# A change to a kernel

A Trainium2 kernel in raw Bass. Each change is traced through the code before it is run; then its result is given, and at the end why.

## The inputs

From the reference program:

~~~python
D_MODEL = 1024
BATCH = 1
SEQ = 256
DEPTH = 2
HEAD_DIM = 64
N_MIX_HEADS = D_MODEL // HEAD_DIM
CONV_WIDTH = D_MODEL // 4
CONV_GROUPS = CONV_WIDTH // HEAD_DIM
RET_HEADS = (N_MIX_HEADS - CONV_GROUPS) // 2
MOBA_HEADS = N_MIX_HEADS - CONV_GROUPS - RET_HEADS
RET_WIDTH = RET_HEADS * HEAD_DIM
MOBA_WIDTH = MOBA_HEADS * HEAD_DIM
IN_COLS = 4 * RET_WIDTH + 3 * MOBA_WIDTH + 3 * CONV_WIDTH
CONV_K = 3
RET_CHUNK = 128
MOBA_BLOCK = 256
MOBA_TOPK = 3
MOBA_Q_CHUNK = 16
REL_BUCKETS = 32
REL_MAX_DIST = 128
ROPE_BASE = 10000.0
D_FF = 256 * ((8 * D_MODEL // 3 + 255) // 256)
DN_ALPHA = (2.0 * DEPTH) ** 0.25
DN_BETA = (8.0 * DEPTH) ** -0.25
LN_EPS = 1e-5
F32 = jnp.float32
CTX_LEN = 256
GRID_W = 64
N_Q_HEADS = 8
N_KV_HEADS = 2
GQA_GROUP = N_Q_HEADS // N_KV_HEADS
Q_WIDTH = N_Q_HEADS * HEAD_DIM
KV_WIDTH = N_KV_HEADS * HEAD_DIM
CONV_WIDTH_2 = D_MODEL - Q_WIDTH
CONV_KERNEL = 31
IN_COLS_2 = Q_WIDTH + 2 * KV_WIDTH + 2 * CONV_WIDTH_2
Q_BLOCK = 128
def setup_inputs(seed=0):
    out = dict(first_inputs(seed))
    for name, value in second_inputs(seed + 1).items():
        if name != "x":
            out[name + "_2"] = value
    return out
def setup_inputs(seed=0):
    import zlib
    import numpy as np
    out = dict(_drawn_inputs(seed))
    spreads = {}
    factors = {'rel_bias': 3.522,
     'q_gain_2': 8.0,
     'k_gain_2': 8.0,
     'conv_b_2': 3.861,
     'ln_g_2': 4.602,
     'ln_b_2': 5.14,
     'beta_attn_2': 5.265,
     'beta_conv_2': 5.383,
     'final_g_2': 2.825}
    for name, (base, spread) in spreads.items():
        noise = np.random.default_rng([zlib.crc32(name.encode()), seed]).standard_normal(out[name].shape)
        drawn = base * np.exp(spread * noise) if base else spread * noise
        out[name] = __import__('jax').numpy.asarray(drawn.astype(out[name].dtype))
    for name, factor in factors.items():
        out[name] = (out[name] * factor).astype(out[name].dtype)
    return out
~~~

## The kernel

This version passes the check below. Parts that the changes do not touch are left out, as marked.

~~~python
from collections import namedtuple
from contextlib import ExitStack
import concourse.bass as bass
import numpy as np
from concourse import mybir
F32 = mybir.dt.float32
I32 = mybir.dt.int32
U32 = mybir.dt.uint32
ALU = mybir.AluOpType
ACT = mybir.ActivationFunctionType
AX = mybir.AxisListType.X
P = 128
D = 1024
# ... lines 14 to 16 left out
L = 2
# ... lines 18 to 34 left out
EH, EK, TOPK = 8, 128, 16
PICKS = EH * TOPK
WORDS = 6
N_EXP = EK * EK
LOW = -3.0e38
RING = 8
BESIDE = RING + TT
(SLOT_ROWS, SLOT_G, SLOT_PROJ, SLOT_KV, SLOT_W0B, SLOT_W1B, SLOT_W0A, SLOT_W1A,
 SLOT_W2A, SLOT_W2B, SLOT_W3A, SLOT_W3B) = range(12)
SLOT_FROM_TO = [(0, 72), (0, 76), (0, 76), (0, 76), (0, 256), (0, 256), (24, 256), (24, 256), (76, 256), (76, 256), (76, 256), (76, 256)]
SLOTS_OF_CHUNK = [(SLOT_W0A, SLOT_W0B), (SLOT_W1A,), (SLOT_W2A, SLOT_W2B), (SLOT_W3A, SLOT_W3B)]
PLACES = 8
Fetch = namedtuple("Fetch", ["slot", "place", "turn", "follows", "first"])
def ring_plan(n_rows):
    last, of_row, turns, in_place = [-1] * len(SLOT_FROM_TO), [], [0] * PLACES, [-1] * PLACES
    for n in range(n_rows):
        slot = min((i for i, (a, b) in enumerate(SLOT_FROM_TO) if a <= n < b), key=lambda i: (last[i], i))
        place = slot % PLACES
        of_row.append(Fetch(slot, place, turns[place], in_place[place], last[slot] < 0))
        last[slot] = in_place[place] = n
        turns[place] += 1
    return of_row, turns, last
ROW_AT, TURNS_TAKEN, LAST_USE = ring_plan(256)
NSCALE = 4
TAP_HEADS = 12
def taps_at(i):
# ... lines 61 to 66 stand in the diff
WCOL = 4096
MODS_N, MODP, MODW = 6, 4, D // 4
MOD_SETUP, MOD_BESIDE = 2, 6
# ... lines 70 to 72 left out
PAIRED = sum((a1 - a0) * nb for a0, a1, nb in PAIRED_ROWS)
# ... lines 74 to 77 left out
PER_LAYER = ("inputs_loaded rows_loaded late_rows_loaded stored groups_done dve_step silu_ready gates_loaded stat_ready "
             "root_ready norm_ready xT_ready cols_ready proj_ready conv_in_ready rot_ready qkT_ready max_ready probs_ready "
# ... lines 80 to 86 left out
        self.n, self.at = 0, {}
    def mark(self, *name):
        self.n += 1
        self.at[name] = self.n
# ... lines 91 to 93 left out
class Banks:
    def __init__(self, pe, banks):
        self.pe, self.banks, self.i, self.read_out = pe, banks, 0, {}
    def take(self, sem, value):
        b = self.banks[self.i % len(self.banks)]
        self.i += 1
        self.hold(b, sem, value)
# ... lines 101 to 108 left out
    def hold(self, b, sem, value):
        if b in self.read_out:
            self.pe.wait_ge(*self.read_out[b])
        self.read_out[b] = (sem, value)
# ... lines 113 to 126 left out
def program(nc, A, out):
    with ExitStack() as ctx:
        named = {}
        def sem(name):
            return ctx.enter_context(nc.semaphore(name))
        def sbuf(name, shape, dt=F32, at=None):
            named[name] = named.get(name, 0) + 1
            name += f"_{named[name]}" if named[name] > 1 else ""
            return (at or ctx).enter_context(nc.sbuf_tensor(name, shape, dt))
        mod_stored = [sem(f"mod_stored{i}") for i in range(2)]
        row_landed = [sem(f"row_landed{i}") for i in range(BESIDE)]
        pair_landed = [sem(f"pair_landed{i}") for i in range(PLACES)]
        first_loaded = [sem(f"first_loaded{i}") for i in range(WS)]
        raw_loaded = sem("raw_loaded")
        small_loaded = sem("small_loaded")
        gains_loaded = sem("gains_loaded")
        x_loaded = sem("x_loaded")
        cleared = sem("cleared")
        consts_loaded = sem("consts_loaded")
        mod_read = sem("mod_read")
        mod_loaded = [sem(f"mod_loaded{i}") for i in range(3)]
        mod_bias_loaded = sem("mod_bias_loaded")
        keys_loaded = sem("keys_loaded")
        up_loaded = [sem(f"up_loaded{i}") for i in range(UPS)]
        down_loaded = [sem(f"down_loaded{i}") for i in range(2)]
        left_used = sem("left_used")
# ... lines 153 to 159 stand in the diff
            return Signals(weights_loaded=[sem(f"weights_loaded{i}_{which}") for i in range(WS)],
                           **{name: sem(f"{name}_{which}") for name in PER_LAYER})
# ... lines 162 to 178 left out
        X = sbuf("X", [P, TT, D])
# ... lines 180 to 182 left out
        ROWS = sbuf("ROWS", [P, RING, D])
        H = sbuf("H", [P, TT, D])
        ACC = sbuf("ACC", [P, TT, D])
        PROD = sbuf("PROD", [P, D])
# ... lines 187 to 193 left out
        XF = X[:].rearrange("p t d -> p (t d)")
        MODB = XF[0:1, 0:D]
        MODS = XF[:, D:D + 2 * MODW].rearrange("p (i n) -> p i n", i=2)
        COEF = sbuf("COEF", [P, TT, PICKS])
        BASE = sbuf("BASE", [P, 1])
        IDXV = [COEF[:, 1, :].bitcast(I32), sbuf("IDXV", [P, PICKS], I32)[:]]
        KV = sbuf("KV", [P, 2 * D])
# ... lines 201 to 204 left out
        x_dram = A["x"].rearrange("o (t p) d -> p (o t) d", p=P)
        ctx_dram = A["ctx_2"].rearrange("o (t p) d -> p (o t) d", p=P)
        out_dram = out.rearrange("o (t p) d -> p (o t) d", p=P)
        one_by_one = A["peer_uv_2"].rearrange("l n (c d) -> (l n c) d", c=2)
        in_pairs = A["peer_uv_2"].rearrange("l n e -> (l n) e")
        def wview(name, l, o, n):
            return A[name][:, D * o:D * (o + n)].rearrange("l (p k n) -> l p k n", p=P, k=DK)[l]
# ... lines 212 to 215 left out
            def link(ins):
                ins.then_inc(s.dve_step, 1)
                dve.wait_ge(s.dve_step, count.next())
# ... lines 219 to 253 left out
        def small_rows(sp, l):
            sp.dma_start(COLR[0:TAPS2, :], A["conv_w_2"][l]).then_inc(small_loaded, 16)
            for i, name in enumerate(("conv_b_2", "beta_attn_2", "beta_conv_2")):
                sp.dma_start(COLR[TAPS2 + i:TAPS2 + i + 1, :], A[name].rearrange("(o l) n -> l o n", o=1)[l]).then_inc(small_loaded, 16)
            for i, name in enumerate(("q_gain_2", "k_gain_2")):
                sp.dma_start(GAIN[:, i, :], A[name].rearrange("(o l) n -> l o n", o=1)[l].to_broadcast([P, HD])).then_inc(gains_loaded, 16)
            for i, name in enumerate(("ln_g_2", "ln_b_2")):
                sp.dma_start(LNR[:, i, :], A[name].rearrange("(o l) n -> l o n", o=1)[l].to_broadcast([P, CW2])).then_inc(gains_loaded, 16)
        def raw_load(sp, l):
            sp.dma_start(RAW[0:3 * FT, :], A["ffn_conv_w"].rearrange("l k (f p) -> l (k f) p", p=P)[l]).then_inc(raw_loaded, 16)
            sp.dma_start(RAW[3 * FT:3 * FT + 6, :], A["conv_w"].rearrange("l k (f p) -> l (k f) p", p=P)[l]).then_inc(raw_loaded, 16)
        def pair_slot(n):
            slot = ROW_AT[n].slot
            if slot < SLOT_W0B:
                return B["EARLY"][slot]
            i, half = {SLOT_W0B: (0, 1), SLOT_W1B: (1, 1), SLOT_W0A: (0, 0), SLOT_W1A: (1, 0),
                       SLOT_W2A: (2, 0), SLOT_W2B: (2, 1), SLOT_W3A: (3, 0), SLOT_W3B: (3, 1)}[slot]
# ... lines 271 to 278 left out
        def beside_slot(l, n):
            i = (l * 2 * PICKS + n) % BESIDE
            return ROWS[:, i, :] if i < RING else ACC[:, i - RING, :]
# ... lines 282 to 298 stand in the diff
        def mod_piece(g, j):
            if MOD_HOME[g] in PIECES:
                return PIECES[MOD_HOME[g]][j].rearrange("p (k n) -> p k n", k=DK)
# ... lines 302 to 310 left out
        def mod_src(g):
            l, i = divmod(g, MODS_N)
            n = P * D * D // P
            return A["w_mod_2"][l, i * n:(i + 1) * n].rearrange("(p j k n) -> p j k n", p=P, j=MODP, k=DK)
# ... lines 315 to 322 left out
        def mod_bias(sp, g):
            l, i = divmod(g, MODS_N)
            sp.dma_start(mod_bias_row(g), A["b_mod_2"][l:l + 1, i * D:(i + 1) * D]).then_inc(mod_bias_loaded, 16)
        def mod_pe(pe, s, banks, groups, g):
            pe.wait_ge(mod_landed(g), 16 * sum(MODP if MOD_HOME[i] in PIECES else 1 for i in range(g + 1) if mod_landed(i) is mod_landed(g)))
# ... lines 328 to 358 left out
        def stream_buffers(ph, latent):
            B = {}
            B["KTC"] = KV[:, 0:L * KVH * S].rearrange("p (l h s) -> p l h s", l=L, h=KVH)
            B["VC"] = KV[:, L * KVH * S:KV_WORDS].rearrange("p (l t n) -> p l t n", l=L, t=TT)
            B["QR"] = sbuf("QR", [P, TT, QW + 2 * KVW], at=ph)
            B["T1"] = PROD[:, 0:TT * 320].rearrange("p (t n) -> p t n", t=TT)
            B["QKT"] = sbuf("QKT", [P, 2 * D], at=ph)
            B["QT"] = B["QKT"][:, 0:D].rearrange("p (k s) -> p k s", k=QH // 2)
            B["KT"] = B["QKT"][:, D:2 * D].rearrange("p (h s) -> p h s", h=KVH)
            B["V"] = sbuf("V", [P, 2 * TT, KVW], at=ph)
            if latent:
                B["SCALE"] = sbuf("SCALE", [P, NSCALE, P], at=ph)
            B["SUM"] = sbuf("SUM", [P, 2, TT * QH], at=ph)
            B["NMAX"] = sbuf("NMAX", [P, TT * QH], at=ph)
            B["BN"] = sbuf("BN", [P, TT, 8], at=ph)
            B["TV"] = sbuf("TV", [P, 2 * EH, TOPK], at=ph)
            B["PROJ2"] = sbuf("PROJ2", [P, 2 * D if latent else TT * QKV2], at=ph)
            B["PROJ"] = B["PROJ2"][:, 0:TT * QKV2].rearrange("p (t n) -> p t n", t=TT)
            B["COLC"] = sbuf("COLC", [P, CW2 // P, TAPS2 + 3], at=ph)
            B["MODC"] = sbuf("MODC", [P, 16], at=ph)
            B["ROW"] = [ACC[:, 0, :], ACC[:, 1, :], sbuf("ROW", [P, D], at=ph)[:]]
            AR = ROWS[:].rearrange("p k d -> p (k d)")
# ... lines 381 to 428 left out
        def stream_pe_in(pe, s, banks, groups, B, beside=None, first=0, turned=0):
# ... lines 430 to 451 left out
            pe.wait_ge(s.rot_ready, 1)
# ... lines 453 to 540 left out
        def peer_pe(pe, s, banks, groups, B, heads, first=0):
# ... lines 542 to 581 left out
        def latent_mixer_pe(pe, s, banks, groups, B, first):
# ... lines 583 to 631 left out
            def product(name, t, c, sem, value):
# ... lines 633 to 636 left out
                b = banks.take(sem, value)
# ... lines 638 to 708 left out
        def stream_sp(sp, s, groups, B, l, who, beside=None, first=0, left=False, before=None):
# ... lines 710 to 715 left out
            def gates():
                for i in range(3):
                    sp.dma_start(B["ROW"][i], m[:, (2 + i) * D:(3 + i) * D].to_broadcast([P, D])).then_inc(s.gates_loaded, 16)
# ... lines 719 to 723 left out
            else:
                before()
                gates()
                if left:
                    sp.wait_ge(left_used, LEFT)
                    sp.dma_start(cs_dram[L - 1], H[:, 0, :]).then_inc(s.stored, 16)
                for c in range(4, 8):
                    last = {4: ("proj", 0, 1), 5: ("proj", 1, 1), 6: ("u", 3), 7: ("u", 7)}[c]
                    sp.wait_ge(s.groups_done, groups.of(*last))
                    late_chunk(c)
            sp.wait_ge(s.rot_ready, 1)
            for c in range(2):
                sp.dma_start(B["KEYS"].rearrange("p (h c d) -> p h c d", h=EH, c=2)[:, :, c, :],
                             A["peer_keys_2"][l][:, c].rearrange("h k d -> k h d")).then_inc(s.late_rows_loaded, 16)
# ... lines 738 to 757 left out
        def stream_act_in(act, s, groups, B, nk, beside=None, left=False, turned=0, rooted=0):
# ... lines 759 to 765 left out
            for j in range(8):
# ... lines 767 to 769 left out
                if left and j == 0:
                    act.wait_ge(left_used, 2)
# ... lines 772 to 864 left out
        def latent_mixer_act(act, s, groups, B, left):
# ... lines 866 to 911 left out
            if left:
# ... lines 913 to 923 left out
            for b in (2, 3):
                act.wait_ge(*groups.at["left", b])
# ... lines 926 to 959 left out
        def stream_pool(pool, s, groups, B, left=False):
            if left:
                for i in range(LEFT):
# ... lines 963 to 969 stand in the diff
            for k in range(TAPS2):
# ... lines 971 to 976 stand in the diff
                ins.then_inc(s.stat_ready, 1)
                cur["stat"] += 1
# ... lines 979 to 1010 left out
            stream_dve_norm(dve, s, norms, B, SRC, t)
        def left_sums(dve, i0, i1):
# ... lines 1013 to 1019 stand in the diff
            statistic, inverse, inverse_root, sum_squares = norms
            for t in range(TT):
                if t >= turned:
                    stream_dve_head(dve, s, norms, groups, B, SRC, t)
            if left:
                left_sums(dve, LEFT_SECOND, LEFT)
# ... lines 1026 to 1034 left out
            link(nc.vector.tensor_tensor(q, q, r[:, 0:TT * 10].rearrange("p (t h o) -> p t h o", t=TT, o=1).to_broadcast([P, TT, 10, HD]), ALU.mult))
            for i, (a, b) in enumerate(((0, 8), (8, 10))):
                gain = GAIN[:, i:i + 1, :].rearrange("p (t h) d -> p t h d", t=1)
                ins = nc.vector.tensor_tensor(q[:, :, a:b, :], q[:, :, a:b, :], gain.to_broadcast([P, TT, b - a, HD]), ALU.mult)
            link(ins)
            kdst = B["QR"][:, :, QW:].rearrange("p t (h c d) -> p t h c d", h=KVH, c=2)
            if latent:
                cos, sin = angles(C_COS2), angles(C_SIN2)
                for a, b in ((0, 8), (8, 10)):
# ... lines 1044 to 1048 left out
                    cb, sb_ = cos.to_broadcast([P, TT, n, 32]), sin.to_broadcast([P, TT, n, 32])
# ... lines 1050 to 1066 left out
            if latent:
                for h in range(KVH):
                    nc.vector.tensor_copy(B["KT"][:, h, 0:S], B["KTC"][:].rearrange("p l h s -> p (l h) s")[:, bass.ds(l * KVH + h, 1), :].rearrange("p o s -> p (o s)"))
                link(nc.vector.tensor_copy(B["V"][:, 0:TT, :], B["VC"][:].rearrange("p l t n -> p l (t n)")[:, bass.ds(l, 1), :].rearrange("p o n -> p (o n)").rearrange("p (t n) -> p t n", t=TT)))
            dve.sem_inc(s.rot_ready, 1)
# ... lines 1072 to 1088 left out
        def context_mixer_dve(dve, s, link, norms, groups, B, SRC):
# ... lines 1090 to 1092 left out
            def conv_norm(step):
# ... lines 1094 to 1104 left out
                else:
                    dve.wait_ge(s.conv_read, TT)
                    link(nc.vector.tensor_tensor(B["Y"], B["Y"], LNR[:, 0:1, :].to_broadcast([P, TT, CW2]), ALU.mult))
                    nc.vector.tensor_tensor(B["Y"], B["Y"], LNR[:, 1:2, :].to_broadcast([P, TT, CW2]), ALU.add).then_inc(s.act_in_ready, 1)
# ... lines 1109 to 1239 left out
        def search_for(dve, s, link, B, heads, latent, silus):
# ... lines 1241 to 1265 left out
            def packed(n, h0, h1, picks):
                tf, jf, ei, shift = B["TF"][:, 2 * h0:2 * h1, :], B["JF"][:, :, picks], B["EI"][:, 0:2, picks], B["J"][:, :, picks]
                word = B["TI"][:, 2 * h0:2 * h1, 0:WORDS].bitcast(F32)
                last = TOPK - 2 * WORDS
# ... lines 1270 to 1355 left out
        with ExitStack() as ph:
# ... lines 1357 to 1359 left out
            AR = ROWS[:].rearrange("p k d -> p (k d)")
# ... lines 1361 to 1409 left out
            def setup_sp(sp):
                s = layers[0]
                sp.dma_start(SCR[0:8, :], A["c_2"].rearrange("o (k p) -> (o k) p", p=P)).then_inc(s.inputs_loaded, 16)
                sp.dma_start(SCR[8:16, :], A["c_ctx_2"].rearrange("(k p) -> k p", p=P)).then_inc(s.inputs_loaded, 16)
                sp.dma_start(C[:], A["consts"]).then_inc(consts_loaded, 16)
                for g in range(MOD_SETUP):
                    mod_bias(sp, g)
                sp.dma_start(CX[:], ctx_dram).then_inc(ctx_loaded, 16)
# ... lines 1418 to 1425 left out
            def setup_act(act):
                s, groups = layers[0], of_setup
                act.dma_start(REL[0:REL_BUCKETS, :], A["rel_bias"]).then_inc(s.rows_loaded, 16)
                act.dma_start(BUCK, A["buckets"]).then_inc(s.rows_loaded, 16)
# ... lines 1430 to 1474 left out
            def context_pe(pe):
# ... lines 1476 to 1481 left out
                def beside(banks, i):
                    mod_pe(pe, s, banks, groups, MOD_SETUP + i)
                stream_pe_in(pe, s, banks, groups, BC, beside, first=1, turned=TT)
                context_mixer_pe(pe, s, banks, groups, BC, beside)
# ... lines 1486 to 1489 left out
            def context_sp(sp):
                s, groups = layers[1], of_context
                setup_sp(sp)
                def beside(late_chunk, gates):
# ... lines 1494 to 1509 left out
                stream_sp(sp, s, groups, BC, 0, 1, beside, first=1)
# ... lines 1511 to 1521 left out
                mod_bias(sp, 6)
                mod_load(sp, 7)
                sp.wait_ge(s.groups_done, groups.of("pq", TT - 1, 1))
                mod_load(sp, 8)
                mod_stored_to(sp, 5)
                sp.dma_start(X[:], x_dram).then_inc(x_loaded, 16)
                sp.wait_ge(s.groups_done, groups.of("ps", TT - 1, 1, 1))
                sp.wait_ge(layers[0].stored, 16)
                bias_sp(sp)
                sp.wait_ge(s.groups_done, groups.of("mod", 6))
                mod_bias(sp, 7)
                mod_load(sp, 9)
# ... lines 1534 to 1551 left out
            def context_act(act):
                s, groups = layers[1], of_context
                def beside(i):
                    mod_act(act, s, groups, MOD_SETUP + i)
                setup_act(act)
                stream_act_in(act, s, groups, BC, S, beside, rooted=TT)
                act.wait_ge(consts_loaded, 16)
                context_mixer_act(act, s, groups, BC, beside)
# ... lines 1560 to 1566 left out
            def context_dve(dve):
# ... lines 1568 to 1570 left out
                dve.wait_ge(ctx_loaded, 16)
# ... lines 1572 to 1593 left out
        with ExitStack() as ph:
            PROJ = sbuf("PROJ1", [P, TT, QKV1], at=ph)
            DEC = sbuf("DEC", [P, RET_H, 3 * P], at=ph)
            BIAS = G[:].rearrange("p (h n) -> p h n", h=MOBA_H)
            PP = sbuf("PP", [P, 4 * 3 * P], at=ph)
            CF = sbuf("CF", [P, 6 * S], at=ph)
            COLS = sbuf("COLS", [P, 3 * FT + 6], at=ph)
            ALPHAI = sbuf("ALPHAI", [P, P], at=ph)
            NM = sbuf("NM1", [P, 2 * MOBA_H], at=ph)
            SUM = sbuf("SUM1", [P, 2, 2 * MOBA_H], at=ph)
            BN = sbuf("BN1", [P, TT, 14], at=ph)
# ... lines 1605 to 1622 left out
            def ups_before(l, slot):
                return l * len(range(slot, PAIRS, UPS))
# ... lines 1625 to 1629 left out
            PROJ_CH = [(o, min(512, QKV1 - o)) for o in range(0, QKV1, 512)]
            CONV_CH = [(QKV1, 512), (QKV1 + 512, 256)]
            IN_CH = PROJ_CH + CONV_CH
# ... lines 1633 to 1639 stand in the diff
            of_first = [Groups() for _ in range(L)]
            def first_pe(pe):
                for l in range(L):
                    s, groups = layers[l], of_first[l]
                    banks = Banks(pe, [0, 1, 2, 3])
                    if l == 0:
                        pe.wait_ge(cleared, 1)
                        pe.wait_ge(layers[1].act_out_ready, 1 + TT)
                        pe.wait_ge(layers[1].weights_spread, TT)
                        pe.wait_ge(x_loaded, 16)
                    else:
                        pe.wait_ge(cleared, 2)
                    pe.wait_ge(raw_loaded, 16 * 2 * (l + 1))
                    b = banks.take(s.cols_ready, 1)
                    nc.tensor.transpose(PS[:, b, 0:3 * FT + 6], RAW[:], ident[0:3 * FT + 6, 0:3 * FT + 6]).then_inc(
                        s.groups_done, groups.mark("cols"))
                    for i, (c, t) in enumerate(PROJ_ORDER):
                        n = PROJ_CH[c][1]
                        if i in TURNS:
# ... lines 1659 to 1661 left out
                            for j in range(2):
                                b = banks.take(s.xT_ready, u * 2 + j + 1)
                                for k in range(4):
                                    o = (4 * j + k) * P
                                    ins = nc.tensor.transpose(PS[:, b, k * P:(k + 1) * P], X[:, u, o:o + P], ident)
# ... lines 1667 to 1688 left out
                    pe.wait_ge(s.rot_ready, 1)
# ... lines 1690 to 1752 left out
                    for t in range(TT):
# ... lines 1754 to 1761 left out
                        if t == 1:
                            pe.wait_ge(beside_used, 2 * PICKS * l + EARLY + TURNED + (RET_H + MOBA_H) * PER_HEAD + LATE)
# ... lines 1764 to 1795 left out
            def first_sp(sp):
                for l in range(L):
# ... lines 1798 to 1808 left out
                    last = [("proj", c, 1) for c in range(NPC)]
                    if l == 0:
                        sp.dma_start(DEC[:].rearrange("p h n -> p (h n)"), A["decay"]).then_inc(tables_loaded, 16)
                        sp.dma_start(G[:], bias_dram).then_inc(tables_loaded, 16)
                    for c in range(4, 10):
                        sp.wait_ge(s.groups_done, groups.of(*last[c - 4]))
# ... lines 1815 to 1856 left out
                    if l == 0:
                        sp.wait_ge(beside_used, 2 * PICKS)
                        sp.dma_start(cs_dram[l], PROD[:]).then_inc(s.stored, 16)
            def first_act(act):
# ... lines 1861 to 1872 left out
                for l in range(L):
# ... lines 1874 to 1892 left out
                    act.wait_ge(s.rot_ready, 1)
# ... lines 1894 to 1925 left out
                    for i in range(PAIRS):
                        if i == len(DOTS) - 1:
                            act.wait_ge(beside_used, 2 * PICKS * l + PICKS)
# ... lines 1929 to 1937 left out
            def first_dve(dve):
# ... lines 1939 to 1941 left out
                for l in range(L):
# ... lines 1943 to 1948 left out
                    taken = {"dots": 0, "sums": 0}
                    def dots(n, h):
                        for m in range(taken["dots"], taken["dots"] + n):
                            beside_in(dve, l, m)
                            nc.vector.tensor_tensor_reduce(beside_slot(l, m), beside_slot(l, m), h, 1.0, 0.0, ALU.mult, ALU.add,
                                                           DOT[:, 0, m:m + 1]).then_inc(beside_used, 1)
                        taken["dots"] += n
                    def sums(n):
                        for m in range(taken["sums"], taken["sums"] + n):
                            slot, coef, total = beside_slot(l, PICKS + m), COEF[:, 0, m:m + 1], H[:, 0, :] if l else PROD[:]
                            beside_in(dve, l, PICKS + m)
                            if m == 0:
                                nc.vector.tensor_scalar(total, slot, coef, None, ALU.mult).then_inc(beside_used, 1)
                            else:
                                dve.wait_ge(beside_used, 2 * PICKS * l + PICKS + m)
                                nc.vector.scalar_tensor_tensor(total, slot, coef, total, ALU.mult, ALU.add).then_inc(beside_used, 1)
                        taken["sums"] += n
# ... lines 1966 to 1978 left out
                    ins.then_inc(s.rot_ready, 1)
                    dots(TURNED, in_psum)
                    dve.wait_ge(s.conv_in_ready, 6)
                    dve.wait_ge(s.rot_ready, 1)
# ... lines 1983 to 1993 left out
                    if l == 0:
                        dve.wait_ge(tables_loaded, 32)
# ... lines 1996 to 2046 left out
                    def norm(t, halves, i, rows):
# ... lines 2048 to 2053 left out
                        for n in range(2):
                            ins = nc.vector.tensor_scalar(X[:, t, n * 512:(n + 1) * 512], halves(n), BN[:, t, 12:13],
# ... lines 2056 to 2058 left out
                        link(nc.vector.tensor_tensor(X[:, t, :], X[:, t, :], PROJ[:, 0, rows:rows + D], ALU.mult))
                        nc.vector.tensor_tensor(X[:, t, :], X[:, t, :], PROJ[:, 1, rows:rows + D], ALU.add).then_inc(s.h_ready, 1)
                    dve.wait_ge(s.late_rows_loaded, 32)
                    for t in range(TT):
                        for c in range(2):
                            dve.wait_ge(s.groups_done, groups.of("mix", c, t))
                            cols = slice(c * 512, (c + 1) * 512)
                            nc.vector.scalar_tensor_tensor(X[:, t, cols], X[:, t, cols], ALPHA, PS[:, groups.at["mix", c, t, "bank"], :],
                                                           ALU.mult, ALU.add).then_inc(s.mix_read, 1)
                        dve.wait_ge(s.mix_read, 2 * t + 2)
                        norm(t, lambda n: X[:, t, n * 512:(n + 1) * 512], 1 + t, 0)
                    dve.wait_ge(s.catT_ready, 4)
                    nc.vector.memset(APAD[:, :, :, 0:2], 0.0).then_inc(s.conv_done, 1)
                    def rows_beside(i):
                        if i < len(DOTS):
                            dots(DOTS[i], H[:, l, :])
                        else:
                            if i == len(DOTS):
                                dve.wait_ge(s.gelu_ready, 1)
                                link(nc.vector.tensor_tensor(COEF[:, 0, :], DOT[:, 0, :], WGT[:, l, :], ALU.mult))
                            sums(SUMS[l][i - len(DOTS)])
# ... lines 2080 to 2101 left out
                    for i in range(PAIRS):
                        hidden(i, i % 2)
                    sums(BEHIND)
# ... lines 2105 to 2111 stand in the diff
                        norm(t, lambda n: PS[:, 4 + 2 * t + n, :], 3 + t, D)
                        if t == 0 and l + 1 < L:
                            dve.wait_ge(cleared, 2)
                            columns(l + 1)
                        if l + 1 == L:
# ... lines 2117 to 2123 stand in the diff
                            pool.wait_ge(layers[1].groups_done, of_context.of("mod", L * MODS_N - 1))
                            clear_layer(pool, 0)
                        if l == 0 and n in (0, 2):
                            pool.wait_ge(layers[1].picks_ready, 1 + n // 2)
                        if l == 0 and n == RING:
# ... lines 2129 to 2134 left out
                        if l * 2 * PICKS + n >= BESIDE:
                            pool.wait_ge(beside_used, l * 2 * PICKS + n - BESIDE + 1)
                        index = IDX[:, l, :] if n < PICKS else IDXV[l]
                        nc.gpsimd.indirect_dma_start(
                            beside_slot(l, n), None, one_by_one, bass.IndirectOffsetOnAxis(index[:, n % PICKS:n % PICKS + 1], 0),
                        ).then_inc(row_landed[(l * 2 * PICKS + n) % BESIDE], 16)
        AR = ROWS[:].rearrange("p k d -> p (k d)")
        KX = AR[:, 0:2 * D].rearrange("p (t d) -> p t d", t=TT)
        KS = AR[:, 2 * D:4 * D].rearrange("p (t d) -> p t d", t=TT)
# ... lines 2144 to 2152 left out
        def keys_pe_rows(pe, s, banks, groups):
            pe.wait_ge(s.norm_ready, 2 * TT)
            transposes(pe, s, banks, groups, "kxT", lambda t, k: KS[:, t, k * P:(k + 1) * P], DK, s.xT_ready, 8)
# ... lines 2156 to 2162 left out
        def keys_pe_turn(pe, s, banks, groups):
            pe.wait_ge(s.rot_ready, 2)
            transposes(pe, s, banks, groups, "kT", lambda t, k: KD[:, t, k].rearrange("p c d -> p (c d)"), KVH, s.qkT_ready, 3)
        def keys_sp(sp, s, B):
            sp.wait_ge(s.picks_ready, TT * EH)
            sp.wait_ge(s.stored, 16)
            for dst, src in ((KX, cx_dram.rearrange("p (t d) -> p t d", t=TT)), (KS, cs_dram.rearrange("t p d -> p t d")),
                             (KGATE, mod_dram[0, 1:2, 5 * D:6 * D].to_broadcast([P, D])),
                             (GAIN[:, 1, :], A["k_gain_2"][1:2, :].to_broadcast([P, HD])),
# ... lines 2172 to 2187 left out
            act.wait_ge(s.groups_done, groups.of("kT", 0))
            nc.scalar.copy(B["KTC"][:, 1], PS[:, groups.at["kT", 0, "bank"], :].rearrange("p (k s) -> p k s", k=KVH)).then_inc(s.qkT_ready, 1)
        def keys_dve(dve, s, link, groups, B, statistic, inverse, step):
# ... lines 2191 to 2196 stand in the diff
                    ins = nc.vector.tensor_tensor_reduce(PROD[:], KX[:, t, :], KX[:, t, :], 1.0, 0.0, ALU.mult, ALU.add, st[:, 0, t:t + 1])
                    if t == 0:
                        link(ins)
                statistic(ins)
            elif step == 1:
                r = inverse(8, TT)
                for t in range(TT):
                    nc.vector.tensor_scalar(KS[:, t, :], KX[:, t, :], r[:, t:t + 1], None, ALU.mult).then_inc(s.norm_ready, 1)
# ... lines 2205 to 2214 left out
            else:
                r = inverse(9, TT * KVH)
                link(nc.vector.tensor_tensor(k4, k4, r[:, 0:4].rearrange("p (t h o) -> p t h o", t=TT, o=1).to_broadcast([P, TT, KVH, HD]), ALU.mult))
                for c in range(2):
                    ins = nc.vector.tensor_tensor(KD[:, :, :, c, :], k4, GAIN[:, 1:2, :].rearrange("p (t o) d -> p t o d", t=1).to_broadcast([P, TT, KVH, HD]), ALU.mult)
                ins.then_inc(s.rot_ready, 1)
# ... lines 2221 to 2228 left out
        def group_of(g):
            return 0 if g < TOPK else 1 if g < 2 * TOPK else g // (2 * TOPK) + 1
# ... lines 2231 to 2237 stand in the diff
                    s, groups = layers[l], of_layer[l]
                    if l == 0:
# ... lines 2240 to 2283 left out
            def latent_sp(sp):
                for l in range(L):
# ... lines 2286 to 2292 stand in the diff
                    stream_sp(sp, s, groups, B, l, 0, first=1, left=l == 0, before=before)
                    sp.wait_ge(s.h_ready, TT)
                    sp.dma_start(B["ROW"][2], mod_dram[l][0:1, 5 * D:6 * D].to_broadcast([P, D])).then_inc(s.rows_loaded, 16)
                    if l == 0:
                        keys_sp(sp, s, B)
                    if l + 1 < L:
                        sp.wait_ge(s.rot_ready, 2)
                        small_load(sp, l + 1, 0)
                        pair_in(sp, l, TT * PICKS - 1)
# ... lines 2302 to 2308 stand in the diff
                sp.wait_ge(out_stored, 16 * TT)
            def latent_act_head(act):
                act.wait_ge(cleared, 3)
                stream_act_head(act, layers[0], of_layer[0], B, 0)
            def latent_act(act):
                for l in range(L):
                    s, groups = layers[l], of_layer[l]
                    stream_act_in(act, s, groups, B, 2 * S, left=l == 0, turned=1)
# ... lines 2317 to 2321 left out
                    for n in range(TT * PICKS):
# ... lines 2323 to 2349 left out
                        nc.scalar.activation(COEF[:, t, one], DOT[:, t, one], ACT.Copy, scale=WGT[:, t, one]).then_inc(s.coef_ready, 1)
# ... lines 2351 to 2353 left out
                        nc.scalar.activation(SCALE[:, n % NSCALE, :], ident, ACT.Copy, scale=COEF[:, t, one]).then_inc(s.scale_ready, 1)
                root(act, layers[L - 1], 1, 9, 1.0 / D, 1)
            links, norms = [], []
            def latent_dve_head(dve, t):
# ... lines 2358 to 2362 left out
                stream_dve_stat(dve, norms[0], X, t)
# ... lines 2364 to 2366 left out
                    left_sums(dve, LEFT_FIRST, LEFT_SECOND)
                stream_dve_norm(dve, layers[0], norms[0], B, X, t)
            def latent_dve(dve):
# ... lines 2370 to 2376 stand in the diff
                    statistic, inverse = norms[l][0:2]
                    stream_dve_in(dve, s, link, norms[l], groups, B, X, l, True, 1 + l, left=l == 0, turned=TT - l)
                    within, later = latent_mixer_dve(dve, s, link, norms[l], groups, B, X)
# ... lines 2380 to 2383 left out
                    def onto_stream(t):
                        dve.wait_ge(s.rows_loaded, 16)
                        sums = PS[:, SUMS2[t]:SUMS2[t] + 2, :].rearrange("p n d -> p (n d)")
                        dve.wait_ge(s.scaled_rows_used, (t + 1) * PICKS)
                        link(nc.vector.tensor_tensor(ACC[:, t, :], sums, B["ROW"][2], ALU.mult))
                        nc.vector.tensor_tensor(X[:, t, :], X[:, t, :], ACC[:, t, :], ALU.add).then_inc(s.sums_added, 1)
# ... lines 2390 to 2393 left out
                    for n in range(TT * PICKS):
# ... lines 2395 to 2410 left out
                        if l + 1 == L and n == FINAL_STAT:
                            stream_dve_stat(dve, norms[l], X, 0)
                        if l + 1 == L and n == FINAL_NORM:
                            final(0)
                        if l + 1 < L and n == NEXT_STAT:
                            dve.wait_ge(cleared, 4)
                            stream_dve_stat(dve, norms[l + 1], X, 0)
                        if l + 1 < L and n == NEXT_NORM:
                            stream_dve_norm(dve, layers[l + 1], norms[l + 1], B, X, 0)
# ... lines 2420 to 2424 left out
                stream_dve_stat(dve, norms[L - 1], X, 1)
                final(1)
            def latent_pool(pool):
                for l in range(L):
                    s, groups = layers[l], of_layer[l]
                    stream_pool(pool, s, groups, B, left=l == 0)
                    free = {SLOT_ROWS: [(s.conv_ready, 2)], SLOT_G: [(s.rot_ready, 1), (s.act_in_ready, TT)],
                            SLOT_PROJ: [(s.rot_ready, 1), (s.groups_done, groups.of("keys", 1))], SLOT_KV: [(s.rot_ready, 1)],
# ... lines 2433 to 2436 left out
                    for n in range(TT * PICKS):
# ... lines 2438 to 2445 left out
                        if fetch.first:
                            for which, count in free[fetch.slot]:
                                pool.wait_ge(which, count)
                        nc.gpsimd.indirect_dma_start(
                            pair_slot(n), None, in_pairs, bass.IndirectOffsetOnAxis(IDX[:, t, m:m + 1], 0),
# ... lines 2451 to 2547 left out
~~~

## The check

Each version is built for the chip and then run in the instruction-level simulator with its race detector on. The run must end, and the outputs must be finite and agree with the reference within bounds. A version can fail by a data race, a semaphore race, a deadlock, NaN or inf, wrong values, a read of memory that it has not written, or a refusal by the build. The simulator fills memory that was never written with NaN and refuses most reads of bytes that still belong to an earlier tile.

## Change 1, to the kernel above

~~~diff
--- before.py
+++ after.py
@@ -61,6 +61,11 @@
     return range(TAPS2 * i // TAP_HEADS, TAPS2 * (i + 1) // TAP_HEADS)
 LEFT = 26
 LEFT_FIRST, LEFT_SECOND = 5, 8
+POOLED, POOLED_SLOTS = 14, 3
+BESIDE_ROWS = L * 2 * PICKS - LEFT - POOLED
+def left_slot(i):
+    return i if i < RING else 2 + (i - RING) % (RING - 2)
+ROWS_LANDED = [len(range(i, BESIDE_ROWS, BESIDE)) + sum(left_slot(j) == i for j in range(LEFT)) for i in range(BESIDE)]
 FOUND = [(0, 0, 1), (0, 1, 2)] + [(t, 2 * q, 2 * q + 2) for t in range(TT) for q in range(4) if t + q]
 UPS = 3
 WS = 4
@@ -153,7 +158,7 @@
         beside_used = sem("beside_used")
         ctx_loaded = sem("ctx_loaded")
         tables_loaded = sem("tables_loaded")
-        final_loaded = sem("final_loaded")
+        pooled = sem("pooled")
         final_ready = sem("final_ready")
         out_stored = sem("out_stored")
         def layer_signals(which):
@@ -282,17 +287,39 @@
         def beside_in(engine, l, n):
             n += l * 2 * PICKS
             engine.wait_ge(row_landed[n % BESIDE], 16 * (n // BESIDE + 1))
-        def left_slot(i):
-            return i if i < RING else 2 + (i - RING) % (RING - 2)
         def left_in(engine, i):
             slot = left_slot(i)
-            beside = (L * 2 * PICKS - LEFT - 1 - slot) // BESIDE + 1
+            beside = (BESIDE_ROWS - 1 - slot) // BESIDE + 1
             engine.wait_ge(row_landed[slot], 16 * (beside + (1 if i < RING else 2 + (i - RING) // (RING - 2))))
         def left_fetch(i):
             m = PICKS - LEFT + i
             nc.gpsimd.indirect_dma_start(
                 ROWS[:, left_slot(i), :], None, one_by_one, bass.IndirectOffsetOnAxis(IDXV[L - 1][:, m:m + 1], 0),
             ).then_inc(row_landed[left_slot(i)], 16)
+        def pooled_row(B, j):
+            return (KV[:, 0:D], KV[:, D:2 * D], B["PROJ2"][:, D:2 * D])[j % POOLED_SLOTS]
+        def pooled_fetch(B, j):
+            m = PICKS - LEFT - POOLED + j
+            nc.gpsimd.indirect_dma_start(
+                pooled_row(B, j), None, one_by_one, bass.IndirectOffsetOnAxis(IDXV[L - 1][:, m:m + 1], 0),
+            ).then_inc(row_landed[j % POOLED_SLOTS], 16)
+        def pooled_sums(pool, s, B):
+            total = B["FG"][:]
+            pool.wait_ge(s.rot_ready, 1)
+            for j in range(POOLED_SLOTS - 1):
+                pooled_fetch(B, j)
+            for j in range(POOLED):
+                if j:
+                    pool.wait_ge(pooled, j)
+                if j + POOLED_SLOTS - 1 < POOLED:
+                    pooled_fetch(B, j + POOLED_SLOTS - 1)
+                slot, m = j % POOLED_SLOTS, PICKS - LEFT - POOLED + j
+                pool.wait_ge(row_landed[slot], 16 * (ROWS_LANDED[slot] + j // POOLED_SLOTS + 1))
+                coef = COEF[:, 0, m:m + 1]
+                if j == 0:
+                    nc.gpsimd.tensor_scalar(total, pooled_row(B, j), coef, None, ALU.mult).then_inc(pooled, 1)
+                else:
+                    nc.gpsimd.scalar_tensor_tensor(total, pooled_row(B, j), coef, total, ALU.mult, ALU.add).then_inc(pooled, 1)
         def mod_half(g):
             s0 = {LOWER: 0, UPPER: 2}[MOD_HOME[g]]
             return W[:, s0:s0 + 2, :].rearrange("p s n -> p (s n)").rearrange("p (j k n) -> p j k n", j=MODP, k=DK)
@@ -963,7 +990,7 @@
                     if i >= RING:
                         pool.wait_ge(left_used, i - RING + 3)
                     else:
-                        last = L * 2 * PICKS - LEFT - 1
+                        last = BESIDE_ROWS - 1
                         pool.wait_ge(beside_used, last - (last - left_slot(i)) % BESIDE + 1)
                     left_fetch(i)
             pool.wait_ge(s.cols_ready, 1)
@@ -971,6 +998,8 @@
                 if k in (0, 16):
                     pool.wait_ge(s.groups_done, groups.of(*{0: ("xT", TT - 1, 1), 16: ("u", 7)}[k]))
                 nc.gpsimd.tensor_scalar(diag(k), ident, B["COLC"][:, 3, k:k + 1], None, ALU.mult).then_inc(s.diag_ready, 1)
+            if left:
+                pooled_sums(pool, s, B)
         def norm_steps(dve, s, link):
             cur = {"stat": 0}
             def statistic(ins):
@@ -1013,7 +1042,7 @@
             for i in range(i0, i1):
                 m = PICKS - LEFT + i
                 left_in(dve, i)
-                dve.wait_ge(*((left_used, i) if i else (beside_used, L * 2 * PICKS - LEFT)))
+                dve.wait_ge(*((left_used, i) if i else (beside_used, BESIDE_ROWS)))
                 nc.vector.scalar_tensor_tensor(H[:, 0, :], ROWS[:, left_slot(i), :], COEF[:, 0, m:m + 1], H[:, 0, :], ALU.mult, ALU.add
                                                ).then_inc(left_used, 1)
         def stream_dve_in(dve, s, link, norms, groups, B, SRC, l, latent, stage, left=False, turned=0):
@@ -1633,7 +1662,7 @@
             NPC = len(PROJ_CH)
             EARLY, TURNED, PER_HEAD, LATE = 42, 6, 2, 24
             DOTS = [8, 12, 12]
-            SUMS = [[15] * 8, [13] * 3 + [12] * 5]
+            SUMS = [[15] * 8, [11] * 5 + [10] * 3]
             BEHIND = 2
             PROJ_ORDER = [(c, t) for t in range(TT) for c in range(3)] + [(c, t) for c in range(3, NPC) for t in range(TT)]
             TURNS = {0: 0, 2: 1}
@@ -2105,7 +2134,7 @@
                     dve.wait_ge(s.rows_loaded, 32)
                     for t in range(TT):
                         if t:
-                            sums(PICKS - (LEFT if l else 0) - taken["sums"])
+                            sums(PICKS - (LEFT + POOLED if l else 0) - taken["sums"])
                             if l:
                                 left_sums(dve, 0, LEFT_FIRST)
                         dve.wait_ge(s.groups_done, groups.of(*(("down_first",), ("down", PAIRS - 1))[t]))
@@ -2117,7 +2146,7 @@
                             latent_dve_head(dve, t)
             def first_pool(pool):
                 for l in range(L):
-                    fetches = 2 * PICKS - (LEFT if l else 0)
+                    fetches = 2 * PICKS - (LEFT + POOLED if l else 0)
                     for n in range(fetches):
                         if l == 0 and n == 2:
                             pool.wait_ge(raw_loaded, 16 * 2)
@@ -2191,6 +2220,8 @@
             k4 = KVS[:, :, 0:KVW].rearrange("p t (h d) -> p t h d", h=KVH)
             if step == 0:
                 dve.wait_ge(keys_loaded, 16 * 6)
+                dve.wait_ge(pooled, POOLED)
+                link(nc.vector.tensor_tensor(KS[:, L - 1, :], KS[:, L - 1, :], B["FG"][:], ALU.add))
                 link(nc.vector.tensor_tensor(KS, KS, KGATE.rearrange("p (o d) -> p o d", o=1).to_broadcast([P, TT, D]), ALU.mult))
                 link(nc.vector.tensor_tensor(KX, KX, KS, ALU.add))
                 for t in range(TT):
@@ -2231,7 +2262,7 @@
         with ExitStack() as ph:
             B = stream_buffers(ph, True)
             SCALE = B["SCALE"]
-            FG = sbuf("FG", [P, D], at=ph)
+            FG = B["FG"] = sbuf("FG", [P, D], at=ph)
             of_layer = [Groups() for _ in range(L)]
             def latent_pe(pe):
                 for l in range(L):
@@ -2286,7 +2317,7 @@
                     s, groups = layers[l], of_layer[l]
                     def before():
                         if l == 0:
-                            sp.wait_ge(beside_used, L * 2 * PICKS - LEFT)
+                            sp.wait_ge(beside_used, BESIDE_ROWS)
                         else:
                             sp.wait_ge(layers[0].sums_added, TT)
                     sp.wait_ge(cleared, 3 + l)
@@ -2302,7 +2333,7 @@
                         for c in range(WS):
                             sp.wait_ge(s.scaled_rows_used, max(LAST_USE[i] for i in SLOTS_OF_CHUNK[c]) + 1)
                             first_load(sp, c, L + l + 1)
-                sp.dma_start(FG[:], A["final_g_2"].rearrange("(o n) -> o n", o=1).to_broadcast([P, D])).then_inc(final_loaded, 16)
+                sp.dma_start(FG[:], A["final_g_2"].rearrange("(o n) -> o n", o=1).to_broadcast([P, D])).then_inc(tables_loaded, 16)
                 for t in range(TT):
                     sp.wait_ge(final_ready, t + 1)
                     sp.dma_start(out_dram[:, t, :], X[:, t, :]).then_inc(out_stored, 16)
@@ -2370,7 +2401,7 @@
                 def final(t):
                     r = norms[L - 1][1](8 + t, 1)
                     if t == 0:
-                        dve.wait_ge(final_loaded, 16)
+                        dve.wait_ge(tables_loaded, 3 * 16)
                     nc.vector.scalar_tensor_tensor(X[:, t, :], X[:, t, :], r[:, 0:1], FG[:], ALU.mult, ALU.mult).then_inc(final_ready, 1)
                 for l in range(L):
                     s, groups, link = layers[l], of_layer[l], links[l]
~~~

### Trace

1. The hunks in order.
 - Constants: POOLED=14, POOLED_SLOTS=3, BESIDE_ROWS, a moved `left_slot`, and ROWS_LANDED.
 - Semaphore `final_loaded` becomes `pooled`.
 - `left_in` counts from BESIDE_ROWS.
 - New `pooled_row`, `pooled_fetch`, `pooled_sums`: rows in KV halves and PROJ2's upper half, landing on `row_landed[0..2]`, summed on GpSimd into FG.
 - `stream_pool`: `last` changes, and `pooled_sums` runs after the diag loop when `left`.
 - `left_sums` waits for BESIDE_ROWS.
 - SUMS[1] shrinks; the trailing `sums` and `fetches` subtract POOLED.
 - `keys_dve` waits for `pooled` and adds FG into KS[:, 1].
 - FG is published as B["FG"].
 - `before` waits for BESIDE_ROWS.
 - The final_g load and its wait move to `tables_loaded`.

2. Row counts. The context has 256 rows over 128 partitions, and PICKS = 8*16 = 128. BESIDE_ROWS = 512-26-14 = 472. Layer 1 fetches 256-40 = 216 rows, and 256+216 = 472. DVE does 128 dots: 42+6+24+24 = 96, plus 8+12+12 = 32. The sums before the tail are 5*11+3*10 = 85, plus BEHIND 2 = 87, and the tail takes 88-87 = 1. `beside_used` ends at 256+128+88 = 472, so all three waits on it that the diff changes can be met. Rows m = 0..87, 88..101 (pooled) and 102..127 (left) cover every pick once.

3. Left slots. BESIDE is 10. For i=0, `last`=471 gives 471-1+1 = 471, the use of index 470, which is slot 0's last. For slot 2, 471-9+1 = 463, the use of index 462. In `left_in`, slot 0 has (471-0)//10+1 = 48 landings and waits for 49. Slot 2 has 47, so i=2 waits for 48, i=8 for 49, i=14 for 50 and i=20 for 51. The new totals agree with the fetch sequence.

4. Pooled landings. ROWS_LANDED is 48+1 = 49 for slots 0 and 1, and 47+4 = 51 for slot 2. Trip j=0 waits for 16*50 on slot 0. Trip j=2 waits for 16*52 on slot 2. Trip j=7 uses slot 1 and waits for 16*(49+2+1) = 832. Trip j=13 uses slot 1 and waits for 16*(49+4+1) = 864. Fetches on slot 1 are j=1,4,7,10,13, so five follow 49, and 54 is reached.

5. Could two DMAs in flight share one of these semaphores, which the Trainium skill's DMA page warns lets partial increments mix? Before the first pooled fetch the Pool waits `s.rot_ready, 1`. DVE raises it after `left_sums(dve, LEFT_SECOND, LEFT)`, which consumed the last of the 26 left rows, so those have landed. Fetch j+3 is issued in trip j+1, after `pool.wait_ge(pooled, j + 1)`, hence after row j landed and was used. Never two at once.

6. Trips by hand. Before the loop, rows 0 and 1 go to KV[0:D] and KV[D:2D]. j=0 fetches row 2 into PROJ2[D:2D] and writes FG from row 0. j=1 waits for pooled 1, then fetches row 3 over slot 0, whose reader has completed. j=11 waits for 11 and fetches row 13 over slot 1, last read by j=10. j=12 waits for 12 and fetches nothing. j=13 waits for 13, reads KV[D:2D] and FG, and increments to 14. The accumulation in FG is separated each time by a completion wait, so no stale running sum arises.

7. Are KV and PROJ2 dead at the start? KTC and VC are copied to KT and V before `dve.sem_inc(s.rot_ready, 1)`, with a link on the last copy. PROJ is released for pair rows by the same count. But SP loads KEYS after rot_ready, and SLOT_PROJ also waits for ("keys", 1), so KEYS lies in PROJ2. "pq" has two chunks, 1024 query columns, so each half-key is 64 wide and KEYS takes 8*2*64 = 1024 words. Its offset is in a left-out line; a placement in the first D words avoids the third row, and a start at D would not fit the context version's 1536-word buffer. No collision is shown.

8. Operands. `coef` is a [P,1] column of COEF[:, 0], written by DVE in first layer 1 and reached through rot_ready. IDXV[1] has its own buffer. All operands are SBUF, so the PSUM ban on GpSimd is respected. Whether GpSimd takes `scalar_tensor_tensor` is not stated by the Trainium skill; `tensor_scalar` there already passes. FG was already allocated, so space does not grow.

9. Liveness. `pooled_sums` needs only rot_ready and its own DMAs. It follows every diag, so the convolution is not held behind it. DVE waits for pooled 14 in `keys_dve`, after rot_ready. No cycle is visible.

10. The consumer. KS is loaded from cs_dram with t as layer index, and cs_dram[L-1] holds H[:, 0]. Adding FG to KS[:, L - 1] restores the missing 14 rows before the gate multiply, with a link behind it. `tables_loaded` reaches 32 in the first stage and 48 with final_g, and SP issues that load after layer 1's work, far past pooled 14. The FG overwrite is ordered.

11. What follows j=13 on the Pool queue? `stream_pool` ends with no wait for pooled 14. The pair loop then fetches. ring_plan at n=0,1,2,3 picks slots 0,1,2,3: n=2 goes to SLOT_PROJ and n=3 to SLOT_KV. PROJ2's last reader is j=11, covered by the wait for pooled 12. KV[0:D] is read last by j=12, covered by the wait for 13. KV[D:2D] is read by j=13, and n=3 writes all of KV.

12. Does anything order these? `free` for SLOT_KV is `[(s.rot_ready, 1)]`, which passed long before. The loop's other waits stand in left-out lines, but the diff does not change them and they cannot name `pooled`. They might depend on it indirectly through picks. The only other waiter is DVE in `keys_dve`, whose data SP loads after `picks_ready, TT * EH`. Row n=3 belongs to group 0, FOUND (0, 0, 1), the first head, so that chain comes later.

13. Is queue order enough? The Trainium skill's GPSIMD page says consecutive Pool instructions are no barrier between the Q7 cores, and completion gates only what waits on the semaphore. The DMA's descriptors come from a pair of cores and its data is moved by separate engines. So the write can, by rule, meet the read of j=13. The time gap from the key search is usually long, but it is not an order. COEF[:, 0, 101], rewritten later by ACT, rests on the same missing completion.

14. Weighing: counts, semaphores, values and liveness hold. The first unclosed access is the fetch of n=3 into KV against the GpSimd read of KV[:, D:2D] at j=13. It is a race if the detector demands a completion wait between Pool compute and a Pool-issued DMA; if queue order satisfies it, the version passes. The forecast is a data race, held with moderate confidence.

Verdict before the run: it fails with a data race (chance of passing: 48 in 100).

### Result

The version was refused by the build.

~~~text
ValueError: I-20518: Engine Pool is invalid for TensorScalarPtr instruction. Must be DVE. A scalar_tensor_tensor runs only on the Vector engine (DVE), and the compiler refuses the program. Use nc.vector.scalar_tensor_tensor
  line 2508, in _: latent_pool(pool)
  line 2461, in latent_pool: stream_pool(pool, s, groups, B, left=l == 0)
  line 1002, in stream_pool: pooled_sums(pool, s, B)
  line 322, in pooled_sums: nc.gpsimd.scalar_tensor_tensor(total, pooled_row(B, j), coef, total, ALU.mult, ALU.add).then_inc(pooled, 1)
~~~

## Trying a fix

The message refuses a TensorScalarPtr instruction on Pool: `scalar_tensor_tensor` runs only on DVE. The call chain ends at line 322, the `else` branch of `pooled_sums`, which the change added. Trip j=0 emits an accepted `tensor_scalar`, so j=1 is the first refused trip; step 8 had left the question open. A repair that keeps the sums on GpSimd must multiply and add in two instructions, with a wait or an explicit drain between them. Scaling the landed row in place needs no space. Row j then brings `pooled` to 2*j+1, so the waits become 2*j-1 at the head of trip j and 2*14-1 = 27 in `keys_dve`. No other printed GpSimd call uses this form. Steps 11 to 13 also show no completion wait before the pair fetches overwrite KV; one wait for 27 closes that.

~~~diff
--- before.py
+++ after.py
@@ -311,5 +311,5 @@
             for j in range(POOLED):
                 if j:
-                    pool.wait_ge(pooled, j)
+                    pool.wait_ge(pooled, 2 * j - 1)
                 if j + POOLED_SLOTS - 1 < POOLED:
                     pooled_fetch(B, j + POOLED_SLOTS - 1)
@@ -320,5 +320,8 @@
                     nc.gpsimd.tensor_scalar(total, pooled_row(B, j), coef, None, ALU.mult).then_inc(pooled, 1)
                 else:
-                    nc.gpsimd.scalar_tensor_tensor(total, pooled_row(B, j), coef, total, ALU.mult, ALU.add).then_inc(pooled, 1)
+                    nc.gpsimd.tensor_scalar(pooled_row(B, j), pooled_row(B, j), coef, None, ALU.mult).then_inc(pooled, 1)
+                    pool.wait_ge(pooled, 2 * j)
+                    nc.gpsimd.tensor_tensor(total, total, pooled_row(B, j), ALU.add).then_inc(pooled, 1)
+            pool.wait_ge(pooled, 2 * POOLED - 1)
         def mod_half(g):
             s0 = {LOWER: 0, UPPER: 2}[MOD_HOME[g]]
@@ -2221,5 +2224,5 @@
             if step == 0:
                 dve.wait_ge(keys_loaded, 16 * 6)
-                dve.wait_ge(pooled, POOLED)
+                dve.wait_ge(pooled, 2 * POOLED - 1)
                 link(nc.vector.tensor_tensor(KS[:, L - 1, :], KS[:, L - 1, :], B["FG"][:], ALU.add))
                 link(nc.vector.tensor_tensor(KS, KS, KGATE.rearrange("p (o d) -> p o d", o=1).to_broadcast([P, TT, D]), ALU.mult))
~~~

Both remaining instruction forms are ones GpSimd has, and each dependent pair is separated by a wait. The count ends at 1 + 13*2 = 27, which both final waits ask for, and a slot is refilled only after its row was added. No buffer or semaphore is added. The main risk is a fault the refusal hid: a left-out buffer in the upper half of PROJ2, such as KEYS, could overlap the third pooled row. Passing is more likely than not. Chance of passing: 72 in 100.

The patched version passed the check.

The run confirms that both GpSimd forms build and that the counts up to 27 can be met; the patched version was not run on a chip. The patch cures the fault for the check and keeps the 14 rows on GpSimd. It gives up the one-instruction update: each trip after the first waits once more, between scaling and adding. No run tested the version without the closing wait before the pair fetches, so the runs do not show whether the check asks for it.

## Why change 1 failed

The rule that decides the case comes from the message: a `scalar_tensor_tensor` belongs to the Vector engine alone, whatever its operands and waits. Before the change, the printed code kept that rule. Every weighted row sum of this form was issued through `nc.vector`, and the Pool's own arithmetic on the diagonals used `tensor_scalar`. The build refuses the program as it is put together, so no count or wait in it was tested.

On a chip. The build refuses this version, so no program exists and nothing reaches a chip.

The trace in hindsight. Step 8 went wrong. It left open whether GpSimd takes `scalar_tensor_tensor`, then let the presence of `tensor_scalar` on that engine stand in for an answer. The two are different instructions. In the printed code before the change every `scalar_tensor_tensor` is `nc.vector`, and the diff alone moves one to `nc.gpsimd`; that was a warning, though not the rule itself. Step 14 then gave the build refusal no weight.

Steps 11 to 13 named another fault: no printed wait orders the pair fetch of n=3 into KV after the Pool's read at j=13. The message does not touch it, and the version with change 1 alone never reached the race detector, so whether it would have been reported is not known. The patched version ends `pooled_sums` with `pool.wait_ge(pooled, 2 * POOLED - 1)`, so it does not have that gap. The counts of steps 2 to 4 hold on recount.

To carry over. When a change moves work to an engine that did not issue that instruction before, check each instruction's legality on that engine by its exact name; that a simpler one such as `tensor_scalar` is accepted there does not show that `scalar_tensor_tensor` is.
